# A change to a kernel

A Trainium2 kernel in raw Bass. Each change is traced through the code before it is run; then its result is given, and at the end why.

## The inputs

From the reference program:

~~~python
D_MODEL = 1024
BATCH = 1
SEQ = 512
DEPTH = 1
CHUNK = 64
N_META = 16
META_PAD = (CHUNK - N_META % CHUNK) % CHUNK
RMS_EPS = 1e-6
GLA_HEADS = 4
GLA_DK = D_MODEL // 8
GLA_DV = D_MODEL // 4
GLA_GATE_RANK = 16
GLA_GATE_NORM = 16.0
GLA_QK = GLA_HEADS * GLA_DK
GLA_VW = GLA_HEADS * GLA_DV
SSD_D_INNER = 2 * D_MODEL
SSD_HEADDIM = 64
SSD_HEADS = SSD_D_INNER // SSD_HEADDIM
SSD_GROUPS = 4
SSD_HPG = SSD_HEADS // SSD_GROUPS
SSD_STATE = 128
SSD_CONV = 4
SSD_BC = SSD_GROUPS * SSD_STATE
SSD_XBC = SSD_D_INNER + 2 * SSD_BC
PEER_HEADS = 8
PEER_N_KEYS = 128
PEER_N_EXPERTS = PEER_N_KEYS * PEER_N_KEYS
PEER_KEY_DIM = 256
PEER_HALF = PEER_KEY_DIM // 2
PEER_TOPK = 16
PEER_BLOCK = 256
IN_SPLITS = (GLA_QK, GLA_QK, GLA_VW, GLA_VW, GLA_GATE_RANK, SSD_D_INNER, SSD_XBC, SSD_HEADS, D_MODEL, D_MODEL)
IN_WIDTH = GLA_QK * 2 + GLA_VW * 2 + GLA_GATE_RANK + SSD_D_INNER + SSD_XBC + SSD_HEADS + 2 * D_MODEL
MIX_W = D_MODEL
HEAD_DIM = 64
ATTN_W = MIX_W // 2
def setup_inputs(seed=0):
    out = dict(first_inputs(seed))
    for name, value in second_inputs(seed + 1).items():
        if name != "x":
            out[name + "_2"] = value
    return out
def setup_inputs(seed=0):
    import zlib
    import numpy as np
    out = dict(_drawn_inputs(seed))
    spreads = {}
    factors = {'attn_sinks_2': 5.375,
     'mix_post_norm_2': 3.501,
     'ffn_pre_norm_2': 3.547,
     'conv_b_2': 6.953,
     'ffn_post_norm_2': 4.627}
    for name, (base, spread) in spreads.items():
        noise = np.random.default_rng([zlib.crc32(name.encode()), seed]).standard_normal(out[name].shape)
        drawn = base * np.exp(spread * noise) if base else spread * noise
        out[name] = __import__('jax').numpy.asarray(drawn.astype(out[name].dtype))
    for name, factor in factors.items():
        out[name] = (out[name] * factor).astype(out[name].dtype)
    return out
~~~

## The kernel

This version passes the check below. Parts that the changes do not touch are left out, as marked.

~~~python
from contextlib import ExitStack
import numpy as np
import concourse.bass as bass
from concourse import mybir
F32 = mybir.dt.float32
F32R = mybir.dt.float32r
U32 = mybir.dt.uint32
ALU = mybir.AluOpType
ACT = mybir.ActivationFunctionType
AX = mybir.AxisListType.X
P = 128
D = 1024
KD = D // P
SEQ = 512
META = 16
L = META + SEQ
NB = SEQ // P
CH = 64
EPS = 1e-6
RING = 4
# ... lines 21 to 23 left out
PEER_HEADS, KEYS, TOPK = 8, 128, 16
# ... lines 25 to 33 left out
    at, out = 0, {}
# ... lines 35 to 77 left out
        self.banks = ctx.enter_context(nc.psum_tensor("banks", [P, 8, 512], F32))
# ... lines 79 to 81 left out
    def sems(self, phase, names):
        self.in_use += [self.nc.alloc_semaphore(name=f"{phase}_{n}") for n in names.split()]
        return self.in_use[-len(names.split()):]
# ... lines 85 to 93 left out
    def const(self, name):
        if name in CONST2_AT:
            a, b = CONST2_AT[name]
            return self.consts2[:, a:b]
        a, b = CONST_AT[name]
        return self.consts[:, a:b]
# ... lines 100 to 114 left out
def norm_phase(k, name, src, dst, weight, groups, tiles, n, add=None):
# ... lines 116 to 119 left out
    with ExitStack() as ctx:
# ... lines 121 to 126 left out
        with nc.Block() as block:
# ... lines 128 to 156 left out
            def _(dve):
                nc.vector.memset(eps[:], EPS).then_inc(scaled, 1)
                done = 1
# ... lines 160 to 178 left out
def product3(nc, to, w, x, start, stop):
    nc.tensor.matmul(to, w[0], x[0], start=start, stop=False)
    nc.tensor.matmul(to, w[0], x[1], start=False, stop=False)
    return nc.tensor.matmul(to, w[1], x[0], start=False, stop=stop)
def split_phase(k, name, src, pair, tiles):
    nc = k.nc
    high_done, low_done = k.sems(name, "high_done low_done")
    high, low = pair
    with nc.Block() as block:
        @block.scalar
        def _(act):
            for t in range(tiles):
                nc.scalar.activation(high[:, t, :], src[:, t, :], ACT.Copy).then_inc(high_done, 1)
        @block.vector
        def _(dve):
# ... lines 194 to 200 stand in the diff
    U = RING
    assert mt % U == 0
    raws = RING if kt <= KD else 2
    per = 4 if halves == 1 else 2
    product, psum_read, gate_out, written, high_done, low_done = k.sems(
# ... lines 206 to 210 left out
    with ExitStack() as ctx:
        def sb(nm, shape, dt=F32):
            return ctx.enter_context(nc.sbuf_tensor(f"{name}_{nm}", shape, dt))
        raw = sb("raw", [P, raws, kt * P])
        high, low = sb("high", [P, 2, kt * P], F32R), sb("low", [P, 2, kt * P], F32R)
        temp = sb("t", [P, 2, n]) if gated else None
        temp2 = sb("t2", [P, n]) if finish == "gate_add" else None
# ... lines 218 to 223 stand in the diff
        def split_source(engine, op, tiles, done):
            if source is not None:
                for t in tiles:
                    engine.wait_ge(x_high, t + 1)
                    op(x[1][:, t, :], source[:, t, :], x[0][:, t, :].bitcast(F32), ALU.subtract).then_inc(done, 1)
        with nc.Block() as block:
# ... lines 230 to 233 left out
            def _(sp):
                with sp.Fori(0, mt // U) as g:
                    for r in range(U):
                        sp.wait_ge(low_done, g * U + (r + 1))
                        sp.dma_start(raw[:, r % raws, :],
                                     w_dram[bass.ds(g * U + r, 1), :, at:at + kt * P].rearrange("a p n -> (a p) n")
                                     ).then_inc(w_in[r % raws], 16)
# ... lines 241 to 246 stand in the diff
                with pe.Fori(0, mt // U) as g:
                    for r in range(U):
                        pe.wait_ge(low_done, g * U + (r + 1 + raws))
                        pe.wait_ge(psum_read, g * U + (r + 1))
                        for c in range(kt):
# ... lines 252 to 278 left out
            def _(dve):
# ... lines 280 to 285 left out
                def turn(g, first):
                    for r in range(U):
                        split(dve, g, r)
                        if r:
                            finish_tile(dve, g, r - 1)
                        elif not first:
                            finish_tile(dve, g - 1, U - 1)
# ... lines 293 to 298 left out
            def _(act):
# ... lines 300 to 306 left out
                for first, end, f in ((0, split_at, func), (split_at, mt // U, ACT.Silu)):
                    if first == end:
                        continue
                    with act.Fori(first, end) as g:
                        for r in range(U):
                            act.wait_ge(product, g * U + (r + 3))
                            if gated:
                                act.wait_ge(gate_out, g * U + (r + 1))
# ... lines 315 to 321 stand in the diff
    return slice(META + b * P, META + (b + 1) * P)
def small_products_phase(k, name, hn, w_low, low, w_dt, dt_raw):
    nc = k.nc
    done, evicted = k.sems(name, "done evicted")
# ... lines 326 to 352 left out
def gla_phase(k, name, hn, low, gate_w, wq, wk, wv, o):
# ... lines 354 to 360 left out
    with ExitStack() as ctx:
        def sb(n, shape):
            return ctx.enter_context(nc.sbuf_tensor(f"{name}_{n}", shape, F32))
        raw = sb("raw", [P, 4, KD * P])
        high, low_w = (ctx.enter_context(nc.sbuf_tensor(f"{name}_{n}", [P, 4, KD * P], F32R)) for n in ("high", "low"))
# ... lines 366 to 373 left out
        S = sb("S", [P, 8, GLA_DV])
        B = k.banks
        ident, tri = k.const("ident"), k.const("tri16")
# ... lines 377 to 379 left out
        def state_bank(c):
            if c == 0:
                return B[:, 1, 0:256]
            bank, at = 4 + 2 * ((c - 1) % 2) + (c - 1) // 4, ((c - 1) // 2 % 2) * 256
# ... lines 384 to 545 left out
    B = k.banks
    (biased, abs_done, u_done, v, neg, sums, diff, e_diff, exps) = k.sems(
        name, "biased abs_done u_done v neg sums diff e_diff exps")
# ... lines 549 to 551 left out
        def sb(nm):
            return ctx.enter_context(nc.sbuf_tensor(f"{name}_{nm}", [P, n], F32))
# ... lines 554 to 561 left out
                def step(ins):
                    ins.then_inc(v, 1)
                    done[0] += 1
                    dve.wait_ge(v, done[0])
# ... lines 566 to 619 left out
    B = k.banks
    T, H, HD = 6, SSD_HPG, SSD_HD
# ... lines 622 to 629 left out
        def sb(n, shape):
            return ctx.enter_context(nc.sbuf_tensor(f"{name}_{n}", shape, F32))
        raw_w = sb("raw_w", [P, 3, KD * P])
        high, low_w = (ctx.enter_context(nc.sbuf_tensor(f"{name}_{n}", [P, 2, KD * P], F32R)) for n in ("high", "low"))
        cw, dg = sb("cw", [P, T, 5]), sb("dg", [P, 4])
        xd, raw, acc = spare[:, 0:4, :], spare[:, 4:6, :], spare[:, 6:8, :]
# ... lines 636 to 639 left out
        S, decay = sb("S", [P, 4, H * HD]), sb("decay", [P, H * HD])
        yt = sb("yt", [P, 2, H * HD])
        ident = k.const("ident")
# ... lines 643 to 899 left out
                            split(g + 1, b - NB + 2)
                    add_skip(NB)
# ... lines 902 to 949 stand in the diff
                def store_part(half, part):
                    if part == 0:
                        sp.wait_ge(copied, (half + 1) * GROUPS)
                    r = slice(part * KEYS_PART, (part + 1) * KEYS_PART)
                    sp.dma_start(w_dram[r, :, half * HALF:(half + 1) * HALF].rearrange("i j n -> j i n"), out[:, r, :]
# ... lines 955 to 961 stand in the diff
                        if last + 4 <= t < last + 8:
                            for part in (2 * (t - last - 4), 2 * (t - last - 4) + 1):
                                store_part(half, part)
# ... lines 965 to 976 stand in the diff
                with sp.Fori(1, TILES // RING) as g:
                    for r in range(RING):
                        sp.wait_ge(a_full, g * RING + (r + 1 - RING))
                        others(g, r, 0)
                        sp.wait_ge(v_low, g * RING + (r + 1 - RING))
                        sp.dma_start(raw[:, r, :], v[bass.ds((g * RING + r) * P, P), :]).then_inc(raw_in[r], 16)
            @program.tensor
            def _(pe):
                def score(b):
# ... lines 986 to 992 stand in the diff
                    pe.wait_ge(hot_done, n + 1)
                    if n >= 2:
                        pe.wait_ge(copied, n - 1)
                    for i in range(PER):
                        last = nc.tensor.matmul(B[:, 2 + n % 2, i * P:(i + 1) * P], cols[:, n % 2, i, :], rws[:, n % 2, i, :],
                                                start=True, stop=True)
# ... lines 999 to 1008 stand in the diff
                score(0)
# ... lines 1010 to 1022 stand in the diff
                            spread(groups[c // 2])
# ... lines 1024 to 1035 stand in the diff
                for r in range(RING):
                    pe.wait_ge(v_low, r + 1)
                    pe.wait_ge(a_low, r + 1)
                    down(r, r == 0, False)
                with pe.Fori(1, TILES // RING - 1) as g:
                    for r in range(RING):
                        pe.wait_ge(v_low, g * RING + (r + 1))
                        pe.wait_ge(a_low, g * RING + (r + 1))
                        down(r, False, False)
                for t in range(TILES - RING, TILES):
# ... lines 1046 to 1056 stand in the diff
                    if t >= 2:
                        act.wait_ge(u_done, t - 1)
                    nc.scalar.activation(high[:, t % 2, :], raw[:, t % RING, :], ACT.Copy).then_inc(u_high, 1)
                def copy_out(n):
# ... lines 1061 to 1064 left out
                    i = (n % GROUPS) * PER
                    nc.scalar.activation(out[:, :, i:i + PER], B[:, 2 + n % 2, :].rearrange("p (t n) -> p n t", t=PER), ACT.Copy
                                         ).then_inc(copied, 1)
                def softmax_exp(b):
# ... lines 1069 to 1082 stand in the diff
                scores_copy(0)
# ... lines 1084 to 1093 stand in the diff
                    if t + 2 < TILES:
                        high_part(t + 2)
                    for n in groups[-1:]:
                        copy_out(n)
                    finish(t)
                    if 1 <= t + 1 < NB:
                        scores_copy(t + 1)
                def split(g, r, first):
                    act.wait_ge(raw_in[r], g * 16 + (16 * TILES // RING + 16))
                    if first and r < 2:
                        act.wait_ge(u_done, TILES - 1 + r)
                    else:
                        act.wait_ge(v_done, g * RING + (r - 1))
# ... lines 1107 to 1112 stand in the diff
                    for r in range(RING):
# ... lines 1114 to 1188 stand in the diff
                    if n >= 2:
                        dve.wait_ge(spread_done, n - 1)
                    four = slice(n * PER, (n + 1) * PER)
                    nc.vector.tensor_tensor(cols[:, n % 2], iota.unsqueeze(1).to_broadcast([P, PER, P]),
                                            chosen[:, 1, four].unsqueeze(2).to_broadcast([P, PER, P]), ALU.is_equal)
                    for i in range(PER):
                        at = slice(n * PER + i, n * PER + i + 1)
# ... lines 1196 to 1206 stand in the diff
                    if first and r < 2:
                        dve.wait_ge(a_stored[r], 16 * TILES // 2)
                    else:
                        dve.wait_ge(a_low, g * RING + (r - 1))
                        dve.wait_ge(a_high, g * RING + (r - 1))
                    nc.vector.tensor_tensor(A[:, r % 2, :], es[:, r, :], ws[:, r, :], ALU.mult).then_inc(a_full, 1)
                    dve.wait_ge(v_high, g * RING + (r + 1))
                    nc.vector.tensor_tensor(low[:, r % 2, :], raw[:, r, :], high[:, r % 2, :].bitcast(F32), ALU.subtract
                                            ).then_inc(v_low, 1)
# ... lines 1216 to 1227 stand in the diff
    nc = k.nc
    B = k.banks
    done, out, high_done, low_done = k.sems(name, "done out high_done low_done")
    w_in = k.sems(name, "w_in0 w_in1")
    W = 2 * P
    PARTS = w_dram.shape[2] // W
    with ExitStack() as ctx:
        raw = ctx.enter_context(nc.sbuf_tensor(f"{name}_raw", [P, 2, KD, W], F32))
        w = [ctx.enter_context(nc.sbuf_tensor(f"{name}_{n}", [P, 2, KD, W], F32R)) for n in ("high", "low")]
        with nc.Block() as block:
# ... lines 1238 to 1269 left out
            def _(act):
                act.wait_ge(done, 1)
                nc.scalar.activation(key[:], B[:, 0, :], ACT.Copy).then_inc(out, 1)
                for j in range(PARTS):
                    act.wait_ge(done, j + 2)
                    n, at = (P, 0) if j == 0 else (W, P + (j - 1) * W)
# ... lines 1276 to 1279 left out
def token_mixers_phase(k, name, q, key, value, sinks, out, rq, rkey, gate, rout):
    nc = k.nc
    B = k.banks
    SC, R_SC = A_HD ** -0.5, P ** -0.5
    (q_tile, scored, masked, max_done, exp_done, inv, normed, turned, turned_out, o_done, o_out, sunk) = k.sems(
        name, "q_tile scored masked max_done exp_done inv normed turned turned_out o_done o_out sunk")
# ... lines 1286 to 1292 left out
    with ExitStack() as ctx:
        def sb(n, shape):
            return ctx.enter_context(nc.sbuf_tensor(f"{name}_{n}", shape, F32))
# ... lines 1296 to 1301 left out
        S = sb("S", [P, NB, P])
        o, cent, sq, std, eps = sb("o", [P, SEQ]), sb("cent", [P, SEQ]), sb("sq", [P, SEQ]), sb("std", [P, SEQ]), sb("eps", [P, 1])
        band, ident = k.const("band"), k.const("ident")
# ... lines 1305 to 1333 left out
                    def turn(u):
                        kv, b = UNITS[u]
                        pe.wait_ge(normed, t * N + u + 1)
                        if u >= 2:
                            pe.wait_ge(turned_out, t * N + u - 1)
                        for j in range(width(b) // P):
                            last = nc.tensor.transpose(B[:, 2 + u % 2, block(j)], pr[:, u % 2, 1 + j * P:1 + (j + 1) * P], ident)
                        last.then_inc(turned, 1)
# ... lines 1342 to 1502 left out
def gated_conv_phase(k, name, x, source, w_dram, taps, y):
    nc = k.nc
    B = k.banks
    product, tap, gelu, y_full, y_high, y_done, high_done, low_done, x_high, x_low = k.sems(
        name, "product tap gelu y_full y_high y_done high_done low_done x_high x_low")
    w_in = k.sems(name, "w_in0 w_in1 w_in2 w_in3")
    with ExitStack() as ctx:
        def sb(n, shape, dt=F32):
            return ctx.enter_context(nc.sbuf_tensor(f"{name}_{n}", shape, dt))
        raw = sb("raw", [P, RING, KD * P])
        w = [sb(n, [P, 2, KD * P], F32R) for n in ("high", "low")]
        conv, ge = sb("conv", [P, RING, SEQ]), sb("ge", [P, 2, SEQ])
        with nc.Block() as block:
# ... lines 1516 to 1534 left out
            def _(dve):
# ... lines 1536 to 1541 left out
                with dve.Fori(0, 2 * FT // RING) as g:
                    for r in range(RING):
# ... lines 1544 to 1553 left out
                        if r % 2 == 1:
# ... lines 1555 to 1558 left out
                            high, low = (a[:, bass.ds(g * 2 + r // 2, 1), :].rearrange("p a n -> p (a n)") for a in y)
# ... lines 1560 to 1569 left out
            def _(act):
# ... lines 1571 to 1584 left out
                def turn(g, first):
                    for r in range(RING):
                        split(g, r)
                        if r < 2 and first:
                            continue
                        part = high_part if r % 2 else gelu_part
                        part(g, 0) if r >= 2 else part(g - 1, 1)
# ... lines 1592 to 1596 left out
def tiled(w, width=P):
    kk, m = w.shape
    return np.ascontiguousarray(w.reshape(kk // P, P, m // width, width).transpose(2, 1, 0, 3)).reshape(m // width, P, -1)
def rows(w):
# ... lines 1601 to 1603 left out
def layout(a):
# ... lines 1605 to 1610 left out
    q, kk, v, g_out, low, z, xbc, dt, ga, gb = np.split(w, cut[:-1], axis=1)
# ... lines 1612 to 1618 left out
    order = np.concatenate(group)
# ... lines 1620 to 1624 left out
    i["skip"] = column(np.repeat(a["ssd_d"][0], SSD_HD))
    i["ssd_norm"] = column(a["ssd_norm_w"][0])
    i["w_up_gla"], i["w_up_ssd"], i["w_out"] = tiled(a["w_up_gla"][0]), tiled(a["w_up_ssd"][0]), tiled(a["w_out"][0])
# ... lines 1628 to 1634 stand in the diff
                            for t in range(4)])
    i["w_qkg2"] = tiled(np.concatenate([qa[:, pairs], qr, kr, gr], 1))
    i["w_kv2"] = rows(np.concatenate([ka, va, vr], 1))
# ... lines 1638 to 1648 left out
def pair_of(nc, ctx, name, tiles, n):
    return [ctx.enter_context(nc.sbuf_tensor(f"{name}_{part}", [P, tiles, n], F32R)) for part in ("high", "low")]
def first_mixer(k, d, h):
    nc = k.nc
    with ExitStack() as ctx:
        def sb(n, shape):
            return ctx.enter_context(nc.sbuf_tensor(n, shape, F32))
# ... lines 1656 to 1658 left out
        gate_w, low = sb("gate_w", [GATE_RANK + 1, 512]), sb("low", [GATE_RANK + 1, L])
        with ExitStack() as scan:
            def sb2(n, shape):
                return scan.enter_context(nc.sbuf_tensor(n, shape, F32))
# ... lines 1663 to 1686 left out
            for half in range(2):
                product_phase(k, f"ups{half}", d["w_up_ssd"], y_pair, KD, KD, SEQ, "add" if half else "copy", dst=mixed_x,
                              at=half * D, source=y_x[:, half * KD:(half + 1) * KD, :])
# ... lines 1690 to 1700 left out
def first_experts(k, d, hx):
    nc = k.nc
    with ExitStack() as ctx:
        def sb(n, shape):
# ... lines 1705 to 1723 stand in the diff
    with ExitStack() as ctx:
        def sb(n, shape):
            return ctx.enter_context(nc.sbuf_tensor(n, shape, F32))
# ... lines 1727 to 1729 left out
        with ExitStack() as inner:
            def sb2(n, shape):
                return inner.enter_context(nc.sbuf_tensor(n, shape, F32))
# ... lines 1733 to 1776 left out
~~~

## The check

Each version is built for the chip and then run in the instruction-level simulator with its race detector on. The run must end, and the outputs must be finite and agree with the reference within bounds. A version can fail by a data race, a semaphore race, a deadlock, NaN or inf, wrong values, a read of memory that it has not written, or a refusal by the build. The simulator fills memory that was never written with NaN and refuses most reads of bytes that still belong to an earlier tile.

## Change 1, to the kernel above

~~~diff
--- before.py
+++ after.py
@@ -194,7 +194,8 @@
             for t in range(tiles):
                 dve.wait_ge(high_done, t + 1)
                 nc.vector.tensor_tensor(low[:, t, :], src[:, t, :], high[:, t, :].bitcast(F32), ALU.subtract).then_inc(low_done, 1)
-def product_phase(k, name, w_dram, x, kt, mt, n, finish, dst=None, other=None, at=0, source=None, silu_from=None):
+def product_phase(k, name, w_dram, x, kt, mt, n, finish, dst=None, other=None, at=0, source=None, silu_from=None,
+                  turn=None):
     nc = k.nc
     halves = 1 if n <= 512 else 2
     w = n // halves
@@ -218,6 +219,8 @@
         def psum(r):
             return k.banks[:, halves * (r % per):halves * (r % per) + halves, 0:w]
         def tile(a, m):
+            if len(a.shape) == 4:
+                return a[:, :, bass.ds(m, 1), :]
             return a[:, bass.ds(m, 1), :].rearrange("p a (h n) -> p (a h) n", h=halves)
         def flat(a, m):
             return a[:, bass.ds(m, 1), :].rearrange("p a n -> p (a n)")
@@ -241,6 +244,9 @@
             @block.tensor
             def _(pe):
                 pe.sem_inc(product, 2)
+                if turn is not None:
+                    for c in range(kt):
+                        nc.tensor.transpose(turn[:, c * P:(c + 1) * P], source[:, c, 0:P], k.const("ident"))
                 if source is not None:
                     pe.wait_ge(x_low, kt - len(range(1, kt, 3)))
                     pe.wait_ge(x_low_pool, len(range(1, kt, 3)))
@@ -315,7 +321,8 @@
                                 nc.scalar.activation(temp[:, r % 2, :].rearrange("p (h n) -> p h n", h=halves), psum(r), f
                                                      ).then_inc(psum_read, 1)
                             else:
-                                nc.scalar.activation(tile(dst, g * U + r), psum(r), f).then_inc(psum_read, 1)
+                                from_bank = psum(r) if len(dst.shape) == 3 else psum(r).rearrange("p h (b n) -> p b h n", n=P)
+                                nc.scalar.activation(tile(dst, g * U + r), from_bank, f).then_inc(psum_read, 1)
 def chunk_cols(c):
     return slice(0, META) if c == 0 else slice(META + (c - 1) * CH, META + c * CH)
 def block_cols(b):
@@ -902,48 +909,72 @@
 SCORE_STEPS = 5 * (2 * PEER_HEADS + PEER_HEADS) + 14
 HALF = 64
 PER = 4
-SPREAD_AT = [start + i for block in range(NB) for start in (12 + 26 * block, 22 + 26 * block) for i in range(HALF // (PER * 4))]
+DENSE = SEQ - P
+EXP_AT = (11, 27, 57, 87)
+SPREAD_AT = [start + i for start in (31, 40, 61, 70, 91, 100) for i in range(HALF // (PER * 4))]
+TAIL = SPREAD_AT[-1] + 1
+ROW_SLOTS = 5
+ROW_SLOTS_V = 4
+DOT_AT = ([18 + i for i in range(12)] + [31, 32, 33, 34] + [35, 36, 36, 37, 38, 38] + [40, 41, 42, 43] + [44 + i for i in range(16)]
+          + [61, 62, 63, 64] + [65, 66, 66, 67, 68, 68] + [70, 71, 72, 73] + [74 + i for i in range(16)]
+          + [91, 92, 93, 94] + [95, 96, 96, 97, 98, 98] + [100, 101, 102, 103])
+DOT_AT += [TAIL + (i * (KEYS - TAIL)) // (P - len(DOT_AT)) for i in range(P - len(DOT_AT))]
+def gathers_after(t):
+    first = 16
+    return [g for g in range(P) if t == (first if g < ROW_SLOTS else min(max(DOT_AT[g - ROW_SLOTS] + 2, first), KEYS - 1))]
 def spread_groups(t):
     if t not in SPREAD_AT:
         return []
     n = SPREAD_AT.index(t)
     return [4 * n + i for i in range(4)]
-def experts_phase(k, name, q, out, keys, hb, u, v, acc, early, w_dram, ws, es):
+def experts_phase(k, name, q, out, keys, hb, u, v, u_rows, by_token, gathered, acc, early, w_dram, ws, es):
     nc = k.nc
     B = k.banks
     H, SIDES = PEER_HEADS, 2 * PEER_HEADS
     LOW = -3.0e38
     TILES = KEYS
-    HALVES = 2 * NB
+    HALVES = DENSE // HALF
     GROUPS = HALF // PER
     STORES = 8
     KEYS_PART = KEYS // STORES
     (scored, scores_out, steps, passed, exp_need, exp_done, turned, chosen_out, hot_done, spread_done, copied,
-     u_high, u_low, u_done, gelu, v_high, v_low, v_done, a_full, a_high, a_low, added) = k.sems(
+     u_high, u_low, u_low_tail, u_done, gelu, v_high, v_low, v_done, a_full, a_high, a_low, added,
+     row_index, rows_ready, dotted, dot_gelu, row_weight, v_used, sparse_turned) = k.sems(
         name, "scored scores_out steps passed exp_need exp_done turned chosen_out hot_done spread_done copied "
-              "u_high u_low u_done gelu v_high v_low v_done a_full a_high a_low added")
+              "u_high u_low u_low_tail u_done gelu v_high v_low v_done a_full a_high a_low added "
+              "row_index rows_ready dotted dot_gelu row_weight v_used sparse_turned")
+    rows_in = k.sems(name, " ".join(f"rows_in{r}" for r in range(ROW_SLOTS)))
+    vrows_in = k.sems(name, " ".join(f"vrows_in{r}" for r in range(ROW_SLOTS_V)))
     raw_in, ws_in, es_in = (k.sems(name, " ".join(f"{n}_in{r}" for r in range(RING))) for n in ("raw", "ws", "es"))
     a_stored = k.sems(name, "a_stored0 a_stored1")
     (w_stored,) = k.sems(name, "w_stored")
     with ExitStack() as ctx:
         def sb(n, shape, dt=F32):
             return ctx.enter_context(nc.sbuf_tensor(f"{name}_{n}", shape, dt))
-        chosen = sb("chosen", [P, 3, SEQ])
+        chosen = sb("chosen", [P, 3, DENSE])
         top, idx, idxf = sb("top", [P, SIDES, TOPK]), sb("idx", [P, SIDES, TOPK], U32), sb("idxf", [P, SIDES, TOPK])
-        cand, crest = sb("cand", [P, H, TOPK * TOPK]), sb("crest", [P, H, TOPK * TOPK])
+        cand = sb("cand", [P, H, TOPK * TOPK])
         best, pos = sb("best", [P, H, TOPK]), sb("pos", [P, H, TOPK], U32)
         parts, partsf = sb("parts", [P, 2, H * TOPK], U32), sb("partsf", [P, 2, H * TOPK])
-        hot = crest[:].rearrange("p h (n a) -> p (h n) a", a=TOPK)
+        hot = cand[:].rearrange("p h (n a) -> p (h n) a", a=TOPK)
         picked, total = sb("picked", [P, 3, H * TOPK]), sb("total", [P, H])
         cols, rws = sb("cols", [P, 2, PER, P]), sb("rows", [P, 2, PER, P])
         raw = sb("raw", [P, RING, KD * P])
         high, low = sb("high", [P, 2, KD * P], F32R), sb("low", [P, 2, KD * P], F32R)
-        A = sb("A", [P, 2, SEQ])
-        ah, al = sb("ah", [P, 2, SEQ], F32R), sb("al", [P, 2, SEQ], F32R)
+        A = sb("A", [P, 2, DENSE])
+        ah, al = sb("ah", [P, 2, DENSE], F32R), sb("al", [P, 2, DENSE], F32R)
+        row_f, row_i, row_w = sb("row_f", [P, P]), sb("row_i", [P, P], U32), sb("row_w", [P, P])
+        dots = sb("dots", [P, P])
+        sparse = gathered[ROW_SLOTS - 1]
         weights = picked[:, 2, :].rearrange("p (h n) -> p h n", h=H)
         iota, iota16 = k.const("iota"), k.const("iota16")
-        def block_of(b):
-            return slice(b * P, (b + 1) * P)
+        def dense_of(b):
+            return slice((b - 1) * P, b * P)
+        def wait_u_low(engine, t):
+            if t < TAIL:
+                engine.wait_ge(u_low, t + 1)
+            else:
+                engine.wait_ge(u_low_tail, t - TAIL + 1)
         with nc.Block() as program:
             @program.sync
             def _(sp):
@@ -955,7 +986,7 @@
                                  ).then_inc(w_stored, 16)
                 for t in range(TILES):
                     if t >= RING:
-                        sp.wait_ge(u_low, t - RING + 1)
+                        wait_u_low(sp, t - RING)
                     sp.dma_start(raw[:, t % RING, :], u[t]).then_inc(raw_in[t % RING], 16)
                     for half in range(HALVES):
                         last = SPREAD_AT[(half + 1) * GROUPS // 4 - 1]
@@ -965,12 +996,12 @@
                 def others(g, r, base):
                     sp.dma_start(ws[:, r, :], w_dram[bass.ds(g * RING + r, 1)].rearrange("a p n -> (a p) n")).then_inc(ws_in[r], 16)
                     sp.dma_start(es[:, r, :], early[bass.ds(g * RING + r, 1)].rearrange("a p n -> (a p) n")).then_inc(es_in[r], 16)
-                sp.wait_ge(chosen_out, NB)
+                sp.wait_ge(chosen_out, NB - 1)
                 sp.wait_ge(w_stored, 16 * STORES * HALVES)
                 for r in range(RING):
                     sp.wait_ge(a_stored[r % 2], 16 * (r // 2 + 1))
                     others(0, r, 0)
-                    sp.wait_ge(u_low, TILES - RING + r + 1)
+                    wait_u_low(sp, TILES - RING + r)
                     sp.dma_start(raw[:, r, :], v[r * P:(r + 1) * P, :]).then_inc(raw_in[r], 16)
                 for s in a_stored:
                     sp.wait_ge(s, 16 * TILES // 2)
@@ -986,7 +1017,7 @@
                     if b:
                         pe.wait_ge(scores_out, b)
                     for r in range(SIDES):
-                        last = nc.tensor.matmul(B[:, 4 + r // 4, (r % 4) * KEYS:(r % 4 + 1) * KEYS], q[:, r, block_of(b)],
+                        last = nc.tensor.matmul(B[:, 2 + r // 4, (r % 4) * KEYS:(r % 4 + 1) * KEYS], q[:, b, r, :],
                                                 keys[:, r, :], start=True, stop=True)
                     last.then_inc(scored, 1)
                 def spread(n):
@@ -999,10 +1030,10 @@
                     last.then_inc(spread_done, 1)
                 def turn(b):
                     pe.wait_ge(steps, (b + 1) * SCORE_STEPS)
-                    if b == 0:
+                    if b == 1:
                         pe.wait_ge(scores_out, NB)
                     else:
-                        pe.wait_ge(chosen_out, b)
+                        pe.wait_ge(chosen_out, b - 1)
                     for j in range(3):
                         last = nc.tensor.transpose(B[:, 4, j * P:(j + 1) * P], picked[:, j, :], k.const("ident"))
                     last.then_inc(turned, 1)
@@ -1010,13 +1041,13 @@
                 for t in range(TILES):
                     groups = spread_groups(t)
                     if groups and groups[0] % (2 * GROUPS) == 0:
-                        turn(groups[0] // (2 * GROUPS))
-                    pe.wait_ge(u_low, t + 1)
+                        turn(groups[0] // (2 * GROUPS) + 1)
+                    wait_u_low(pe, t)
                     if t >= 2:
                         pe.wait_ge(gelu, t - 1)
                     for c in range(KD):
-                        last = product3(nc, B[:, t % 2, :], [a[:, t % 2, c * P:(c + 1) * P] for a in (high, low)],
-                                        [a[:, c, :] for a in hb], c == 0, c == KD - 1)
+                        last = product3(nc, B[:, t % 2, 0:DENSE], [a[:, t % 2, c * P:(c + 1) * P] for a in (high, low)],
+                                        [a[:, c, P:SEQ] for a in hb], c == 0, c == KD - 1)
                         if c == KD - 1:
                             last.then_inc(u_done, 1)
                         if groups and c % 2 == 1:
@@ -1024,12 +1055,13 @@
                     if 1 <= t + 1 < NB:
                         score(t + 1)
                 def down(t, first, end):
-                    order = range(2, KD + 2) if first else range(KD)
-                    for c in order:
-                        if first and c >= KD:
-                            pe.wait_ge(gelu, TILES - 1 + c - KD)
-                        m = c % KD
-                        last = product3(nc, B[:, m, :], [a[:, t % 2, m * P:(m + 1) * P] for a in (high, low)],
+                    order = (2, 3, 4, 5, 0, 1, 6, 7) if first else range(KD)
+                    for m in order:
+                        if first and m < 2:
+                            pe.wait_ge(gelu, TILES - 1 + m)
+                        if first and m == 6:
+                            pe.wait_ge(dotted, P)
+                        last = product3(nc, B[:, m, P:SEQ], [a[:, t % 2, m * P:(m + 1) * P] for a in (high, low)],
                                         [a[:, t % 2, :] for a in (ah, al)], first, end)
                     last.then_inc(v_done, 1)
                 pe.wait_ge(copied, HALVES * GROUPS)
@@ -1046,11 +1078,15 @@
                     pe.wait_ge(v_low, t + 1)
                     pe.wait_ge(a_low, t + 1)
                     down(t, False, t == TILES - 1)
+                pe.wait_ge(v_used, P)
+                for c in range(KD):
+                    last = nc.tensor.transpose(B[:, c, 0:P], sparse[:, c * P:(c + 1) * P], k.const("ident"))
+                last.then_inc(sparse_turned, 1)
             @program.scalar
             def _(act):
                 def scores_copy(b):
                     act.wait_ge(scored, b + 1)
-                    nc.scalar.activation(q[:, :, block_of(b)], B[:, 4:8, :].rearrange("p a (r n) -> p (a r) n", n=KEYS), ACT.Copy
+                    nc.scalar.activation(q[:, b], B[:, 2:6, :].rearrange("p a (r n) -> p (a r) n", n=KEYS), ACT.Copy
                                          ).then_inc(scores_out, 1)
                 def high_part(t):
                     act.wait_ge(raw_in[t % RING], 16 * (t // RING + 1))
@@ -1069,14 +1105,14 @@
                     act.wait_ge(exp_need, b + 1)
                     nc.scalar.activation(weights, weights, ACT.Exp).then_inc(exp_done, 1)
                 def choose(b):
-                    act.wait_ge(turned, b + 1)
-                    nc.scalar.activation(chosen[:, :, block_of(b)], B[:, 4, 0:3 * P].rearrange("p (a n) -> p a n", a=3), ACT.Copy
+                    act.wait_ge(turned, b)
+                    nc.scalar.activation(chosen[:, :, dense_of(b)], B[:, 4, 0:3 * P].rearrange("p (a n) -> p a n", a=3), ACT.Copy
                                          ).then_inc(chosen_out, 1)
                 def finish(t):
                     act.wait_ge(u_done, t + 1)
                     if t >= 2:
                         act.wait_ge(a_stored[t % 2], 16 * (t // 2))
-                    nc.scalar.activation(A[:, t % 2, :], B[:, t % 2, :], ACT.Gelu_apprx_tanh).then_inc(gelu, 1)
+                    nc.scalar.activation(A[:, t % 2, :], B[:, t % 2, 0:DENSE], ACT.Gelu_apprx_tanh).then_inc(gelu, 1)
                     act.wait_ge(gelu, t + 1)
                     act.dma_start(early[t], A[:, t % 2, :]).then_inc(a_stored[t % 2], 16)
                 high_part(0)
@@ -1084,10 +1120,13 @@
                 high_part(1)
                 for t in range(TILES):
                     groups = spread_groups(t)
-                    for b in range(NB):
-                        if t == SPREAD_AT[b * 2 * GROUPS // 4] - 2:
+                    if t == EXP_AT[0]:
+                        softmax_exp(0)
+                    for b in range(1, NB):
+                        start = SPREAD_AT[(b - 1) * 2 * GROUPS // 4]
+                        if t == EXP_AT[b]:
                             softmax_exp(b)
-                        if t == SPREAD_AT[b * 2 * GROUPS // 4]:
+                        if t == start:
                             choose(b)
                     for n in groups[:-1]:
                         copy_out(n)
@@ -1107,6 +1146,8 @@
                     nc.scalar.activation(high[:, r % 2, :], raw[:, r, :], ACT.Copy).then_inc(v_high, 1)
                     act.wait_ge(a_full, g * RING + (r + 1))
                     nc.scalar.activation(ah[:, r % 2, :], A[:, r % 2, :], ACT.Copy).then_inc(a_high, 1)
+                act.wait_ge(dotted, P)
+                nc.scalar.activation(dots[:], dots[:], ACT.Gelu_apprx_tanh).then_inc(dot_gelu, 1)
                 for r in range(RING):
                     split(0, r, True)
                 with act.Fori(1, TILES // RING) as g:
@@ -1114,75 +1155,108 @@
                         split(g, r, False)
             @program.gpsimd
             def _(pool):
+                def gather(g):
+                    if g >= ROW_SLOTS:
+                        pool.wait_ge(dotted, g - ROW_SLOTS + 1)
+                    nc.gpsimd.indirect_dma_start(gathered[g % ROW_SLOTS], None, u_rows,
+                                                 bass.IndirectOffsetOnAxis(ap=row_i[:, g:g + 1], axis=0)
+                                                 ).then_inc(rows_in[g % ROW_SLOTS], 16)
+                def gather_v(g):
+                    if g >= ROW_SLOTS_V:
+                        pool.wait_ge(v_used, g - ROW_SLOTS_V + 1)
+                    nc.gpsimd.indirect_dma_start(gathered[g % ROW_SLOTS_V], None, v,
+                                                 bass.IndirectOffsetOnAxis(ap=row_i[:, g:g + 1], axis=0)
+                                                 ).then_inc(vrows_in[g % ROW_SLOTS_V], 16)
                 for t in range(TILES):
-                    pool.wait_ge(u_high, t + 1)
-                    if t >= 2:
-                        pool.wait_ge(u_done, t - 1)
-                    nc.gpsimd.tensor_tensor(low[:, t % 2, :], raw[:, t % RING, :], high[:, t % 2, :].bitcast(F32), ALU.subtract
-                                            ).then_inc(u_low, 1)
+                    if t < TAIL:
+                        pool.wait_ge(u_high, t + 1)
+                        if t >= 2:
+                            pool.wait_ge(u_done, t - 1)
+                        nc.gpsimd.tensor_tensor(low[:, t % 2, :], raw[:, t % RING, :], high[:, t % 2, :].bitcast(F32),
+                                                ALU.subtract).then_inc(u_low, 1)
+                    for g in gathers_after(t):
+                        if g == 0:
+                            pool.wait_ge(row_index, 3)
+                        gather(g)
+                pool.wait_ge(dotted, P)
+                for g in range(P):
+                    gather_v(g)
             @program.vector
             def _(dve):
                 done = [0]
                 def step(ins):
                     ins.then_inc(steps, 1)
                     done[0] += 1
-                def settle():
+                dots_done = [0]
+                def dot():
+                    g = dots_done[0]
+                    dots_done[0] += 1
+                    dve.wait_ge(rows_in[g % ROW_SLOTS], 16 * (g // ROW_SLOTS + 1))
+                    nc.vector.tensor_tensor_reduce(gathered[g % ROW_SLOTS], gathered[g % ROW_SLOTS], by_token, 1.0, 0.0,
+                                                   ALU.mult, ALU.add, dots[:, g:g + 1]).then_inc(dotted, 1)
+                settled = [0]
+                def settle(dots_to=None):
+                    settled[0] += 1
+                    if dots_to is not None and dots_done[0] < dots_to and settled[0] % 3 != 1:
+                        dot()
                     dve.wait_ge(steps, done[0])
                     dve.sem_inc(passed, 1)
-                def sixteen(rows, values, spare_values, top_of, index_of):
+                def sixteen(rows, values, top_of, index_of, dots_to):
                     for r in range(rows):
                         step(nc.vector.max(top_of(r)[:, 0:8], values(r)))
-                    settle()
+                    settle(dots_to)
                     for r in range(rows):
                         step(nc.vector.max_index(index_of(r)[:, 0:8], top_of(r)[:, 0:8], values(r)))
-                    if spare_values is values:
-                        settle()
+                    settle(dots_to)
                     for r in range(rows):
-                        step(nc.vector.match_replace(spare_values(r), top_of(r)[:, 0:8], values(r), LOW))
-                    settle()
+                        step(nc.vector.match_replace(values(r), top_of(r)[:, 0:8], values(r), LOW))
+                    settle(dots_to)
                     for r in range(rows):
-                        step(nc.vector.max(top_of(r)[:, 8:16], spare_values(r)))
-                    settle()
+                        step(nc.vector.max(top_of(r)[:, 8:16], values(r)))
+                    settle(dots_to)
                     for r in range(rows):
-                        step(nc.vector.max_index(index_of(r)[:, 8:16], top_of(r)[:, 8:16], spare_values(r)))
-                    settle()
-                def route(b):
+                        step(nc.vector.max_index(index_of(r)[:, 8:16], top_of(r)[:, 8:16], values(r)))
+                    settle(dots_to)
+                def route(b, dots_to=None):
+                    settled[0] = 0
                     def score_rows(r):
-                        return q[:, r, block_of(b)]
+                        return q[:, b, r, :]
                     dve.wait_ge(scores_out, b + 1)
                     dve.sem_inc(passed, 1)
-                    sixteen(SIDES, score_rows, score_rows, lambda r: top[:, r, :], lambda r: idx[:, r, :])
+                    sixteen(SIDES, score_rows, lambda r: top[:, r, :], lambda r: idx[:, r, :], dots_to)
                     step(nc.vector.tensor_copy(idxf[:], idx[:]))
                     square = [P, H, TOPK, TOPK]
                     step(nc.vector.tensor_tensor(cand[:].rearrange("p h (a c) -> p h a c", a=TOPK),
                                                  top[:, 0::2, :].unsqueeze(3).to_broadcast(square),
                                                  top[:, 1::2, :].unsqueeze(2).to_broadcast(square), ALU.add))
-                    settle()
-                    sixteen(H, lambda r: cand[:, r, :], lambda r: crest[:, r, :], lambda r: best[:, r, :], lambda r: pos[:, r, :])
-                    if b:
-                        dve.wait_ge(chosen_out, b)
+                    settle(dots_to)
+                    sixteen(H, lambda r: cand[:, r, :], lambda r: best[:, r, :], lambda r: pos[:, r, :], dots_to)
+                    if b > 1:
+                        dve.wait_ge(chosen_out, b - 1)
                     nc.vector.tensor_tensor(weights, best[:], best[:, :, 0:1].to_broadcast([P, H, TOPK]), ALU.subtract
                                             ).then_inc(exp_need, 1)
                     pos_f = pos[:].rearrange("p h n -> p (h n)")
                     step(nc.vector.tensor_scalar(parts[:, 0, :], pos_f, 4, None, ALU.logical_shift_right))
                     step(nc.vector.tensor_scalar(parts[:, 1, :], pos_f, 15, None, ALU.bitwise_and))
-                    settle()
+                    settle(dots_to)
                     step(nc.vector.tensor_copy(partsf[:], parts[:]))
-                    settle()
+                    settle(dots_to)
                     for side in range(2):
                         step(nc.vector.tensor_tensor(hot, partsf[:, side, :].unsqueeze(2).to_broadcast([P, P, TOPK]),
                                                      iota16.unsqueeze(1).to_broadcast([P, P, TOPK]), ALU.is_equal))
-                        settle()
+                        settle(dots_to)
                         h4 = hot.rearrange("p (h n) a -> p h n a", h=H)
                         step(nc.vector.tensor_tensor(h4, h4, idxf[:, side::2, :].unsqueeze(2).to_broadcast(square), ALU.mult))
-                        settle()
+                        settle(dots_to)
                         step(nc.vector.tensor_reduce(picked[:, side, :], hot, AX, ALU.add))
-                        settle()
+                        settle(dots_to)
+                    while dots_to is not None and dots_done[0] < dots_to:
+                        dot()
                     dve.wait_ge(exp_done, b + 1)
                     step(nc.vector.tensor_reduce(total[:], weights, AX, ALU.add))
-                    settle()
+                    settle(dots_to)
                     step(nc.vector.reciprocal(total[:], total[:]))
-                    settle()
+                    settle(dots_to)
                     step(nc.vector.tensor_tensor(weights, weights, total[:].unsqueeze(2).to_broadcast([P, H, TOPK]), ALU.mult))
                     assert done[0] == SCORE_STEPS * (b + 1), done
                 def one_hots(n):
@@ -1196,11 +1270,32 @@
                         last = nc.vector.tensor_scalar(rws[:, n % 2, i, :], iota, chosen[:, 0, at], chosen[:, 2, at],
                                                        ALU.is_equal, ALU.mult)
                     last.then_inc(hot_done, 1)
-                for b in range(NB):
-                    route(b)
-                    dve.wait_ge(chosen_out, b + 1)
-                    for n in range(b * 2 * GROUPS, (b + 1) * 2 * GROUPS):
+                route(0)
+                settle()
+                nc.vector.scalar_tensor_tensor(row_f[:], picked[:, 0, :], float(KEYS), picked[:, 1, :], ALU.mult, ALU.add
+                                               ).then_inc(row_index, 1)
+                nc.vector.tensor_copy(row_w[:], picked[:, 2, :]).then_inc(row_index, 1)
+                dve.wait_ge(row_index, 2)
+                nc.vector.tensor_copy(row_i[:], row_f[:]).then_inc(row_index, 1)
+                for b in range(1, NB):
+                    start = SPREAD_AT[(b - 1) * 2 * GROUPS // 4]
+                    route(b, sum(at < start for at in DOT_AT))
+                    dve.wait_ge(chosen_out, b)
+                    for n in range((b - 1) * 2 * GROUPS, b * 2 * GROUPS):
+                        at = SPREAD_AT[n // 4]
+                        while n % 4 == 0 and DOT_AT[dots_done[0]] < at:
+                            dot()
                         one_hots(n)
+                for t in range(TAIL, TILES):
+                    dve.wait_ge(u_high, t + 1)
+                    dve.wait_ge(u_done, t - 1)
+                    nc.vector.tensor_tensor(low[:, t % 2, :], raw[:, t % RING, :], high[:, t % 2, :].bitcast(F32), ALU.subtract
+                                            ).then_inc(u_low_tail, 1)
+                    while dots_done[0] < P and DOT_AT[dots_done[0]] <= t:
+                        dot()
+                assert dots_done[0] == P
+                dve.wait_ge(dot_gelu, 1)
+                nc.vector.tensor_tensor(dots[:], dots[:], row_w[:], ALU.mult).then_inc(row_weight, 1)
                 def full_and_lows(g, r, first):
                     dve.wait_ge(ws_in[r], g * 16 + 16)
                     dve.wait_ge(es_in[r], g * 16 + 16)
@@ -1216,12 +1311,24 @@
                     dve.wait_ge(a_high, g * RING + (r + 1))
                     nc.vector.tensor_tensor(al[:, r % 2, :], A[:, r % 2, :], ah[:, r % 2, :].bitcast(F32), ALU.subtract
                                             ).then_inc(a_low, 1)
+                def add_row(g, r, first):
+                    dve.wait_ge(vrows_in[r], g * 16 + 16)
+                    if first:
+                        dve.wait_ge(row_weight, 1)
+                        nc.vector.tensor_scalar(sparse, gathered[r], dots[:, 0:1], None, ALU.mult).then_inc(v_used, 1)
+                        return
+                    dve.wait_ge(v_used, g * RING + r)
+                    nc.vector.scalar_tensor_tensor(sparse, gathered[r], dots[:, bass.ds(g * RING + r, 1)], sparse, ALU.mult, ALU.add
+                                                   ).then_inc(v_used, 1)
                 for r in range(RING):
                     full_and_lows(0, r, True)
+                    add_row(0, r, r == 0)
                 with dve.Fori(1, TILES // RING) as g:
                     for r in range(RING):
                         full_and_lows(g, r, False)
+                        add_row(g, r, False)
                 dve.wait_ge(v_done, TILES)
+                dve.wait_ge(sparse_turned, 1)
                 for c in range(KD):
                     nc.vector.tensor_tensor(acc[:, c, :], acc[:, c, :], B[:, c, :], ALU.add).then_inc(added, 1)
 def keys_values_phase(k, name, x, w_dram, key, value):
@@ -1628,7 +1735,7 @@
     i["ln_ffn"], i["ln_final"] = column(a["ln_ffn_w"][0]), column(a["ln_final_w"])
     i["w_q"] = tiled(a["peer_w_q"][0])
     i["keys"] = np.ascontiguousarray(a["peer_sub_keys"][0].reshape(2 * PEER_HEADS, KEYS, P).transpose(2, 0, 1))
-    i["u"], i["v"] = tiled(a["peer_u"][0].T), a["peer_v"][0]
+    i["u"], i["v"], i["u_rows"] = tiled(a["peer_u"][0].T), a["peer_v"][0], a["peer_u"][0]
     w2 = a["w_in_2"][0]
     qa, ka, va, qr, kr, vr, gr = np.split(w2, np.cumsum([512, 128, 128, 512, 512, 512]), axis=1)
     pairs = np.concatenate([np.concatenate([np.arange(t * 64, t * 64 + 64), np.arange((t + 4) * 64, (t + 4) * 64 + 64)])
@@ -1705,19 +1812,23 @@
             return ctx.enter_context(nc.sbuf_tensor(n, shape, F32))
         hb = pair_of(nc, ctx, "hb", KD, SEQ)
         ln_ffn, ln_final = sb("ln_ffn", [P, KD]), sb("ln_final", [P, KD])
-        early = nc.dram_tensor("early_experts", (KEYS, P, SEQ), F32, kind="Internal").ap()
-        w_dram = nc.dram_tensor("expert_weights", (KEYS, KEYS, SEQ), F32, kind="Internal").ap()
+        early = nc.dram_tensor("early_experts", (KEYS, P, DENSE), F32, kind="Internal").ap()
+        w_dram = nc.dram_tensor("expert_weights", (KEYS, KEYS, DENSE), F32, kind="Internal").ap()
         shared = sb("shared", [P, 2 * PEER_HEADS * SEQ + KEYS * HALF])
-        q_end = 2 * PEER_HEADS * SEQ
-        q = shared[:, 0:q_end].rearrange("p (r n) -> p r n", n=SEQ)
+        q_end, q_block = 2 * PEER_HEADS * SEQ, 2 * PEER_HEADS * P
+        normed = shared[:, 0:KD * SEQ].rearrange("p (c n) -> p c n", n=SEQ)
+        q = shared[:, 0:q_end].rearrange("p (b r n) -> p b r n", b=NB, n=P)
         out = shared[:, q_end:q_end + KEYS * HALF].rearrange("p (i n) -> p i n", n=HALF)
         keys = shared[:, q_end:q_end + 2 * PEER_HEADS * KEYS].rearrange("p (r n) -> p r n", n=KEYS)
-        ws = shared[:, 0:RING * SEQ].rearrange("p (r n) -> p r n", n=SEQ)
-        es = shared[:, RING * SEQ:2 * RING * SEQ].rearrange("p (r n) -> p r n", n=SEQ)
+        ws = shared[:, q_block:q_block + RING * DENSE].rearrange("p (r n) -> p r n", n=DENSE)
+        es = shared[:, q_block + RING * DENSE:q_block + 2 * RING * DENSE].rearrange("p (r n) -> p r n", n=DENSE)
+        rows_ring = sb("rows_ring", [P, 3, D])
+        gathered = [rows_ring[:, j, :] for j in range(3)] + [shared[:, j * D:(j + 1) * D] for j in range(2)]
+        by_token = k.banks[:, 6:8, :].rearrange("p a n -> p (a n)")
         load_phase(k, "load2", [(ln_ffn[:], d["ln_ffn"]), (ln_final[:], d["ln_final"]), (keys, d["keys"])])
-        norm_phase(k, "ln2", hx, q, ln_ffn, 1, KD, SEQ)
-        product_phase(k, "pq", d["w_q"], hb, KD, 2 * PEER_HEADS, SEQ, "copy", dst=q, source=q)
-        experts_phase(k, "experts", q, out, keys, hb, d["u"], d["v"], hx, early, w_dram, ws, es)
+        norm_phase(k, "ln2", hx, normed, ln_ffn, 1, KD, SEQ)
+        product_phase(k, "pq", d["w_q"], hb, KD, 2 * PEER_HEADS, SEQ, "copy", dst=q, source=normed, turn=by_token)
+        experts_phase(k, "experts", q, out, keys, hb, d["u"], d["v"], d["u_rows"], by_token, gathered, hx, early, w_dram, ws, es)
         norm_phase(k, "ln3", hx, hx, ln_final, 1, KD, SEQ)
 def second_block(k, d, x2):
     nc = k.nc
~~~

### Trace

1. Hunks in order.
- `product_phase` gains `turn`. Eight PE transposes of `source[:, c, 0:P]` go into `turn`, which is banks 6 and 7. `tile` and the ACT eviction accept a 4-D `dst`.
- Constants: `DENSE` = 384, `EXP_AT`, `SPREAD_AT`, `TAIL`, `ROW_SLOTS` = 5, `ROW_SLOTS_V` = 4, `DOT_AT`, `gathers_after`.
- `experts_phase`: block 0 is handled per token, blocks 1 to 3 stay dense. `crest` is removed. New semaphores are `u_low_tail`, `row_index`, `rows_ready`, `rows_in*`, `vrows_in*`, `dotted`, `dot_gelu`, `row_weight`, `v_used`, `sparse_turned`.
- SP: `wait_u_low`, and `chosen_out` up to NB-1.
- PE: scores move to banks 2 to 5, `turn(b)` starts at 1, outputs become `[0:DENSE]` or `[P:SEQ]`, final transposes go to `B[:, c, 0:P]`.
- ACT: `scores_copy`, `choose`, `finish`, a Gelu on `dots`.
- Pool: gathers of u and v rows. DVE: `dot`, in-place `match_replace`, `low` for the tail, `add_row`.
- Host: `u_rows`. `first_experts`: `normed`, 4-D `q`, `ws`/`es` moved, `rows_ring`, `by_token`.

2. Constants by hand. `SPREAD_AT` holds six starts of four (64/16 = 4): 31..34, 40..43, 61..64, 70..73, 91..94, 100..103. `TAIL` = 104. `DOT_AT` has 12+4+6+4+16 = 42, then 4+6+4+16 = 30, giving 72, then 4+6+4 = 14, giving 86. The right-hand side of `+=` is evaluated once with len 86, so 42 entries are added at `104 + i*24//42`, the last 104+23 = 127. The total is 128. `gathers_after` covers g = 0..4 at t = 16, and g >= 5 at `DOT_AT[g-5]+2` capped at 127.
`DOT_AT` is nondecreasing: 18..29, 31..34, 35..38, 40..43, 44..59, 61 and so on. Gathers therefore go out in g order.

3. `product_phase` with `turn`. `psum(r)` has n = 512, so halves = 1, per = 4 and banks 0 to 3 only. Banks 6 and 7 are free there. `source` is `normed`, written by the norm phase before the Block. Each transpose output is 128 columns: c = 0..3 in bank 6, 4..7 in bank 7, inside a bank each. in is [feature, token], so the result has token on partitions and feature c*128+j on columns, matching u rows of 1024. The operand is fp32 with an fp32 identity; PSUM is fp32. No semaphore is attached; is the write ordered with the DVE reader in the next phase? PE matmuls of this phase follow on the queue, and the skill page says matmuls complete in program order, with their `product` increments awaited by ACT. The Block end also separates phases as it does for other banks.

4. Does `dst=q` overwrite `source=normed`? `normed` occupies shared columns 0..4095; `q` occupies 0..8191 as [b, r, n], tile m writing b*2048+m*128. The first eviction m = 0 writes columns 0..127, 2048..., 4096..., 6144.... Readers of `normed` are ACT's or another engine's high split, the low splits (`x_low`, `x_low_pool`) and the new transposes. PE waits `x_low` and `x_low_pool` for all kt tiles before the first matmul, so the evictions follow all splits. The transposes precede the matmuls on PE and complete before them. ACT waits `product`, incremented by matmuls. Closed by `pe.wait_ge(x_low, ...)` and PE program order. The race detector would see the transitive chain, since the matmul whose increment is awaited lies after the transposes on the same in-order queue.

5. Shapes of the eviction. `tile(dst, m)` on a 4-D a gives `[P, 4, 1, 128]`. `psum(r)` is `[P, 1, 512]` rearranged to `p b h n` = `[P, 4, 1, 128]`. Equal.
The page on operands limits a tensor to a 4-D layout counting partition; `[P,4,1,128]` is four dims.

6. Scores. `B[:, 2+r//4, ...]` with r < 16 uses banks 2..5. Score(b) runs at b = 0 and after t = 0, 1, 2. Hidden groups `spread` use banks 2 and 3 from t = 31, and `turn(1)` uses bank 4. Banks 0 and 1 hold the u products. `score` writes only after `scores_out >= b`. `q[:, b, r, :]` is its lhsT, written by the earlier phase; ACT `scores_copy(b)` writes `q[:, b]` of shape `[P,16,128]` after `scored`, which follows the reads. Source `B[:,2:6,:]` becomes `[P,16,128]`. Good.
Spread at t = 31 writes bank 2 after `scores_copy(3)`. `turn(1)` waits `scores_out >= NB` ahead of it on PE. Closed.

7. `keys` overlaps `out`. `copy_out` writes `out` after spreads, hence after all scores. `gathered[3]`, `gathered[4]` are shared columns 0..2047, which is `q[:, 0]`, as q_block = 16*128 = 2048. Gathers start after `row_index >= 3`. Do DVE reads of `q[:,0]` (in-place `match_replace`, `max_index`) finish first? `route(0)` ends with weights, then `settle()` waits `steps >= 3*...`, then row_index increments. Gather waits 3. Closed. ACT's `scores_copy(0)` write precedes through `scores_out`, PE's reads through `scored`.

8. SCORE_STEPS is 5*24+14 = 134. Counting `route`: sixteen(16) 80, two steps (copy, cand) 82, sixteen(8) 122, parts 2 =124, partsf 125, two sides of 3 =131, total 132, reciprocal 133, weights 134. Matches the assert.
`max_index` before `match_replace` on the same rows now always settles between; in-place `match_replace` is what the old q path already had. `hot` aliases `cand`: last reader of `cand` is the second `max_index`, settled by the end of `sixteen`. At the next b `cand` is rewritten after `hot` reduce settled.

9. `settle(dots_to)`: the dot is issued before the wait, and `passed` increments after. `sem_inc(passed)` per settle counts differ from before? Who waits `passed`? No printed wait changes it, except ACT's softmax_exp, whose first lines (between 1069's unseen head) are left out: only `exp_need, b+1` shows. In `route` settles per b: sixteen 5, so 10, plus cand 1, parts 2, sides 6, 2 more = 21, plus 1. Formerly 1 fewer as q/crest distinction; nothing printed reads `passed`.

10. DVE order versus others: deadlock question. `route(1, dots_to)` with start 31: count of DOT_AT < 31 is 12. Dots 0..11 in route(1) need gathers 0..11. Gather 0..4 at pool t = 16; gather 5 at max(18+2)=20, ..., gather 11 at DOT_AT[6]+2 = 26. Pool at t = 26 needs `u_high >= 27` and `u_done >= 25`, driven by ACT and PE, PE at t needs gelu t-1. ACT at t = 11 does `softmax_exp(0)`, waits `exp_need` 1, met by route(0) without dots. ACT at t = 27 does `softmax_exp(1)`, waiting exp_need 2, which DVE increments after both `sixteen`, in which settles issue dots at up to 2 of 3. By then settles are 11 (1..11), dots at settled%3 != 1: 2,3,5,6,8,9,11 = 7 dots, 0..6; the rest by later settles, before the wait on `exp_done`. Dot 11 needs gather 11 at pool t = 26, after low(26). `u_high` 27: `high_part(t+2)` at ACT t = 24. `u_done` 25 is PE t = 24. PE before t = 31 needs no DVE. So ACT at 27 is blocked only on exp_need 2, needing dots 0..6, gather 6 at 21. Fine.

11. At t = 31: PE `turn(1)` waits steps 268, needing exp_done 2 and dots to 12 met. `choose(1)` then; DVE `chosen_out >= 1`. One_hots n = 0: `while DOT_AT[12]=31 < 31` false. n = 4: at = 32, dot 12 (31), needing gather 12 at DOT_AT[7]+2 = 27. n = 8: dot 13, gather 13 at 28; n = 12 dot 14, gather 14 at 29; n = 16 at = 40: dots with DOT_AT < 40: 22, after the first 12 entries 31,32,33,34,35,36,36,37,38,38; remaining 15..21, dot 21 needs gather 21 at DOT_AT[16]+2 = 37. These precede one_hots(16) wanted by PE at t = 40. Pool at 37 needs only u products to 36: fine. Gather 21 waits `dotted >= 17`, dot 16 done earlier. Then n = 20.. dots 22, 23, 24, where dot 24's gather is at DOT_AT[19]+2 = 40; it precedes one_hots(28) wanted at t = 43. Pool at 40 needs u_high 41 and u_done 39. Fine.

12. route(2): start 61, dots < 61: 12+4+6+4+16 = 42; after one_hots of block 1, done 25. Dots 25..41; dot 41's gather at DOT_AT[36]+2 = 54+2 = 56 (DOT_AT[26]=44, index 36 is 54). ACT stops at t = 57 for exp 2; the while comes after exp_need in the stream, and needs pool at 56: u_high 57 by ACT t = 54, u_done 55. Dots inside the first 11 settles: 7, to dot 31. Fine. PE waits for turn(2) at 61. Block 3 by the same spacing: `EXP_AT` 87, start 91, dots < 91 are 72, dot 71's gather at DOT_AT[66]+2 = 84+2 = 86 (index 56 is 74). Fine: pool 86 needs ACT t = 84.
Block 2's n = 16 start 70: dots < 70, to index 51; gather 51 at DOT_AT[46]+2 = 67 (index 42..45 = 61..64, 46 = 65). Fine.

13. Tail. DVE after block 3 one_hots (n to 95, last at 103: dots < 103). For t = 104: `u_high` 105, `u_done` 103, low write, dots with DOT_AT <= 104. `while n%4==0` loop leaves index at 85 (103): dot 85 runs at t = 104, gather 85 at DOT_AT[80]+2 = 98ish. DOT_AT[86], [87] = 104, [88]: 2*24//42 = 1 → 105. Dot 88's gather at DOT_AT[83]+2 = 103. Dot g at tail time needs gather at DOT_AT[g-5]+2: g = 91, DOT_AT: i = 5 → 106; gather at DOT_AT[86]+2 = 106. Pool in the tail does no wait on u for t >= 104, so gathers flow after t = 103 gated by `dotted` and rows. No cycle: gather g waits dotted g-4, dot g-5 earlier.
Is low buffer t%2 at t = 104 safe against pool low(102) written? `u_done >= 103` means PE t = 102 finished, which follows pool low 102. Good. DVE two inputs at partition 0: same quadrant.

14. PE `wait_u_low`: t >= 104 waits `u_low_tail` t-103. SP raw reload waits the same. `raw` also read by ACT high_part before u_high, which low waits. Good. After: `v` load r waits tail 124+r-103 = 21..24; total tail is 24. Good.

15. PSUM: `down` first. Order 2,3,4,5,0,1,6,7: banks 6, 7 hold `by_token` until `dotted` 128. Wait placed at m == 6, covers 7. Banks 0, 1 wait gelu 127, 128. `start=True` clears the bits of the whole bank on the quadrants that the output touches, here all of them; columns 0..127 are written later by transposes, after all accumulations. The transpose in fp32 with `is_transpose` into `B[:,c,0:P]` may clear the bank's bits, but accumulation ended; data of columns 128..511 stay. But does PE writing B while DVE reads? DVE waits `v_done` 128 and `sparse_turned`. Fine.
Score/spread banks: copied 96 waits exist: HALVES = 6, GROUPS = 16.
Bank 4 in down: `choose(3)` read by ACT before copied finishing in ACT order. Banks 6/7 read by DVE dots while PE writes banks 0..4: different banks.

16. `tensor_tensor_reduce(gathered, gathered, by_token, 1.0, 0.0, mult, add, dots)`: one SBUF, one PSUM input spanning two banks, out SBUF over its own input. Legal: at most one PSUM tensor. In place elementwise, same addresses. The dot waits `rows_in[g%5] >= 16*(g//5+1)`; gather g+5 waits dotted g+1, so one DMA in flight per semaphore. The next write to the slot follows the reading and writing. Good.

17. `dots` Gelu by ACT after `dotted` 128; DVE times row_w after `dot_gelu`. `row_w` copy counted by `row_index`: is `row_index >= 2` ambiguous? Both increments are DVE in order, and the wait takes both. Index 3 is the third. Picked[2] reuse by route(1): weights written by DVE subtract after row_w copy; the wait under `b > 1` is not taken. route(1)'s write to `weights` follows `dve.wait_ge(row_index, 2)`. Good. `best` etc. safe. ACT `softmax_exp(1)` after exp_need 2.
But `turn(1)` reads `picked` for b = 1, route(2) waits chosen_out 1. Good.

18. `split(0, r, True)` deadlock? ACT waits `dotted` 128 before splits; the lines above in `split` are a def. DVE reaches dot_gelu after all dots; all 128 dots depend on PE t to 127, ACT finish to 127. Fine. PE down(0) waits v_low.

19. `gather_v` after `dotted` 128: slots 0..3 only; `sparse` is slot 4 = shared 1024..2047. `gathered[3]` is shared 0..1023. `ws` begins at 2048: 4*384 = 1536 → 3584; `es` to 5120 ≤ 8192. SP's `others` writes 2048..5119 after `chosen_out` 3, so q[1..3] reads ended: route(3) is done via turn steps, and PE/ACT earlier. `out` at 8192 disjoint. 
gather_v slot reuse waits `v_used >= g-3`. add_row increments v_used per row: g*4+r+1. `wait v_used g*RING+r` gives the prior sum settled. v_used 128 = P. TILES//RING = 32 turns; vrows 32*16. Good. add_row(0, r, r==0) for r=1 waits v_used 1. `sparse` after dot 124's (slot 4, g = 124) write: same-engine, earlier, with row_weight and dot_gelu after dotted 128. row_weight waited once before row 0; later ones follow in queue.
sparse is token-major, transposed gives feature rows and token columns 0..127 in B[:,c,0:P]; acc adds. Values agree: gelu(dot)*weight*v.

20. Row index = picked0*128 + picked1, up to 16383, exact in fp32; `tensor_copy` F32 to U32. `early`/`w_dram` orientation: expert tile t = first key, `rws` uses chosen[0], consistent with i*KEYS+j. Row of u: `peer_u[0]` is `[16384,1024]` before `.T`. `v` used the same.

21. Space. Removed: `crest` 8 KiB per partition; `chosen` -1.5, A, ah, al -3 KiB: total -12.5. Added: rows_ring 12 KiB, row_f/row_i/row_w/dots 2 KiB: +14 net 1.5 KiB. The total cannot be formed from the printed lines.

22. Semaphore count: added 8 + 5 + 4 = 17; part of the `k.in_use` handling is left out. `copied` for store_part uses (half+1)*GROUPS, unchanged. `wait copied` inside SP at t in [last+4, last+8): last for half 5 = 103, stores at 107..110; half 0 last 34: 38..41. But `out` reuse: copy_out for half 1 begins at t = 40, and its guard is in left-out lines 1061 to 1064, presumably waiting on `w_stored`. SP half 0 stores at t up to 41, with wait `u_low` 38. ACT blocked at t = 40 on stores issued in SP at t = 41: SP's t = 41 needs wait_u_low(37), available. SP is ahead of ACT. Fine. SP loads of raw at t = 41 come before and need only u_low.

23. Weighing. No fault was found. The riskiest new access is the gather into `gathered[3]`/`[4]` over `q[:, 0]`, closed by `pool.wait_ge(row_index, 3)` after `settle()`. Unclosed are the space total and the left-out guards. The forecast is a pass.

Verdict before the run: it passes the check (chance of passing: 77 in 100).

### Result

The version passed the check. It also gave the right result on a Trainium2 chip.

## Why change 1 passed

A near version failed with a data race:

~~~text
RaceCondition: Single-core race (core 0)
READ(experts_top) without proper synchronization with prior op WRITE(experts_top) which is DVE instruction #951, but this READ is only synchronized with DVE instructions through #950.
Prior Instruction I-13260 : DVE Max out=[dt.float32@experts_top_set+224:[[256, 128], [1, 8]]] in=[dt.float32@shared_set+3840:[[16384, 128], [1, 128]]]  update:S[experts_steps]++1
Current Instruction I-13278 : DVE MaxIndex out=[dt.uint32@experts_idx_set+224:[[256, 128], [1, 8]]] in=[dt.float32@experts_top_set+224:[[256, 128], [1, 8]], dt.float32@shared_set+3840:[[16384, 128], [1, 128]]]  update:S[experts_steps]++1
~~~

From that version to this one:

~~~diff
--- before.py
+++ after.py
@@ -1177,5 +1177,5 @@
                     for g in gathers_after(t):
                         if g == 0:
-                            pool.wait_ge(row_index, 1)
+                            pool.wait_ge(row_index, 3)
                         gather(g)
                 pool.wait_ge(dotted, P)
@@ -1273,9 +1273,9 @@
                 route(0)
                 settle()
-                step(nc.vector.scalar_tensor_tensor(row_f[:], picked[:, 0, :], float(KEYS), picked[:, 1, :], ALU.mult, ALU.add))
-                step(nc.vector.tensor_copy(row_w[:], picked[:, 2, :]))
-                settle()
+                nc.vector.scalar_tensor_tensor(row_f[:], picked[:, 0, :], float(KEYS), picked[:, 1, :], ALU.mult, ALU.add
+                                               ).then_inc(row_index, 1)
+                nc.vector.tensor_copy(row_w[:], picked[:, 2, :]).then_inc(row_index, 1)
+                dve.wait_ge(row_index, 2)
                 nc.vector.tensor_copy(row_i[:], row_f[:]).then_inc(row_index, 1)
-                done[0] -= 2
                 for b in range(1, NB):
                     start = SPREAD_AT[(b - 1) * 2 * GROUPS // 4]
~~~

The easiest place to break is the count that every `settle()` relies on. `settle()` waits `dve.wait_ge(steps, done[0])`, which covers the earlier ops only while each `steps` increment is matched in `done`. The new row arithmetic sits between `route(0)` and `route(1)`. In this version its three ops increment `row_index` instead. `dve.wait_ge(row_index, 2)` orders `row_f` and `row_w` before the `row_i` copy, and the gathers wait `pool.wait_ge(row_index, 3)`.

The near version made two of them steps, then ran `done[0] -= 2`. That kept the 134-per-block assert, but a semaphore is not taken back, so `steps` stood at 136 while `done` was 134. In `route(1)` the settle after sixteen `max` ops waited for 150, which row 13 already met. Rows 14 and 15 were uncovered. The message names row 14: `experts_top_set+224` is 14*16 and `shared_set+3840` is 2048+14*128, with the read synchronized through #950 while the write is #951.

The rule is in the code and the message: a wait on a semaphore that only one engine's ops increment covers that engine's ops only up to the last increment that the wait counts. The VectorE page adds that the DRAIN does not make a same-engine read-after-write safe. By the same count `turn(1)`, waiting for 268, could start two steps early (not run).

The trace in hindsight. The forecast was right. Steps 8 and 17 decided it: 134 steps per block agree with the assert, and the row ops are ordered on `row_index`. No step asked whether extra increments could put `steps` ahead of `done`.

False steps:
- Step 7, "waits `steps >= 3*...`": the value is 134.
- Step 5, "a 4-D layout counting partition": the SBUF page puts the partitions in a separate `num_active_channels` count, outside the step and count pairs. The two shapes are equal all the same.
- Step 9, that the first lines of `softmax_exp` are left out: its whole body is printed, and `act.wait_ge(exp_need, b + 1)` is its first line.
- Step 10, "PE before t = 31 needs no DVE": PE has no direct wait on DVE there, but it waits `u_low`, and Pool waits `row_index` at t = 16 and `dotted` from t = 20 before its later `low` ops. There is still no cycle, since gather g waits only for dot g-5, whose gather came earlier.
- Step 11, "`DOT_AT[19]+2` = 40": `DOT_AT[19]` is 37, giving 39.
- Step 13, "`DOT_AT[80]+2` = 98ish": `DOT_AT[80]` is 98, giving 100.
- Step 18, "all 128 dots depend on PE t to 127": the last wait on PE before them is `u_done` 126, which is PE t = 125.

None changes the verdict.

Step 22 guessed the `copy_out` guard in left-out lines, and step 21 could not total the space. The pass settles both doubts for this build.

To carry over. When instructions are added between counted phases, check that every increment of a shared semaphore is matched in the Python counter its waits use. Lowering that counter satisfies an assert but weakens every later wait; give the added work its own semaphore and count its waits.
